# A change to a kernel

A Trainium2 kernel in raw Bass for eight cores. Each change is traced through the code before it is run; then its result is given, and at the end why.

## The inputs

From the reference program:

~~~python
D_MODEL = 1024
BATCH = 4
SEQ = 4096
DEPTH = 1
CTX_LEN = 256
GRID_W = 64
D_ATTN = 512
N_HEADS_A = 8
HEAD_DIM = D_ATTN // N_HEADS_A
D_CONV = D_MODEL - D_ATTN
CONV_WIDTH = 31
NA_ROWS = 8
NA_COLS = 16
Q_BLOCK_COLS = 16
K_BLOCK_COLS = Q_BLOCK_COLS + NA_COLS
D_FF = 2816
FFN_CONV_WIDTH = 3
EPS = 1e-6
ATTN_SCALE = HEAD_DIM ** -0.5
SPLITS = [D_ATTN, 2 * D_ATTN, 3 * D_ATTN, 3 * D_ATTN + D_CONV]
kernel_name = 'hybrid_natten_conformer_dit_layer'
def setup_inputs(seed: int = 0) -> dict:
    key = jax.random.key(seed)
    ks = jax.random.split(key, 20)
    D = D_MODEL
    n_in = 3 * D_ATTN + 2 * D_CONV
    def nrm(k, shape, scale):
        return jax.random.normal(k, shape, jnp.float32) * scale
    return {
        'x': nrm(ks[0], (BATCH, SEQ, D), 1.0),
        'c': nrm(ks[1], (BATCH, D), 1.0),
        'ctx': nrm(ks[2], (BATCH, CTX_LEN, D), 1.0),
        'c_ctx': nrm(ks[3], (D,), 1.0),
        'w_mod': nrm(ks[4], (DEPTH, D, 6 * D), D ** -0.5),
        'b_mod': nrm(ks[5], (DEPTH, 6 * D), 0.02),
        'g_norm1': 1.0 + nrm(ks[6], (DEPTH, D), 0.05),
        'w_in': nrm(ks[7], (DEPTH, D, n_in), D ** -0.5),
        'rpb': nrm(ks[8], (DEPTH, N_HEADS_A, 2 * NA_ROWS - 1, 2 * NA_COLS - 1), 0.5),
        'conv_w': nrm(ks[9], (DEPTH, CONV_WIDTH, D_CONV), CONV_WIDTH ** -0.5),
        'conv_b': nrm(ks[10], (DEPTH, D_CONV), 0.02),
        'ln_g': 1.0 + nrm(ks[11], (DEPTH, D_CONV), 0.05),
        'ln_b': nrm(ks[12], (DEPTH, D_CONV), 0.02),
        'w_out': nrm(ks[13], (DEPTH, D, D), D ** -0.5),
        'g_norm2': 1.0 + nrm(ks[14], (DEPTH, D), 0.05),
        'w_up': nrm(ks[15], (DEPTH, D, 2 * D_FF), D ** -0.5),
        'ffn_conv_w': nrm(ks[16], (DEPTH, FFN_CONV_WIDTH, 2 * D_FF), FFN_CONV_WIDTH ** -0.5),
        'ffn_conv_b': nrm(ks[17], (DEPTH, 2 * D_FF), 0.02),
        'w_down': nrm(ks[18], (DEPTH, D_FF, D), D_FF ** -0.5),
        'g_final': 1.0 + nrm(ks[19], (D,), 0.05),
    }
~~~

## The kernel

This version passes the check below. Parts that the changes do not touch are left out, as marked.

~~~python
import numpy as np
from contextlib import ExitStack
import concourse.bass as bass
import concourse.mybir as mybir
from concourse.bass_utils import run_bass_kernel_spmd
F32 = mybir.dt.float32
BF16 = mybir.dt.bfloat16
AF = mybir.ActivationFunctionType
ALU = mybir.AluOpType
D = 1024
NT = 19
NOWN = 16
NQ = 17
TOK = NT * 128
NQT = NQ * 128
DFF = 2816
NFC = 22
EPS = 1e-6
FF_GROUPS = [4, 4, 4, 4, 3, 3]
GSTART = [sum(FF_GROUPS[:i]) for i in range(6)]
GMAX = 4
FF_BLOCKS = [(0, 410), (410, 410), (820, 410), (1230, 410), (1640, 408)]
NTAB = 13
GROUPS = [(0, 2), (2, 4), (6, 4), (10, 4), (14, 3), (17, 2)]
GATES = (8, 9, 10, 11, 20, 21, 22, 23)
CN = 512
CBLOCKS = [(2048, 16)] + [(b * CN, CN) for b in range(4)]
UB = CN + 28
UW = 15 + NQT + 1
H2W = 2 + NOWN * 128
NFRONT = NT + 2
ETAB = [(h, t0, n) for h in range(8) for (t0, n) in ((0, 7), (7, 6))]
class Engine:
    def __init__(self, e):
        self.e = e
        self.seen = {}
    def wait_ge(self, sem, count):
        if count > self.seen.get(id(sem), 0):
            self.e.wait_ge(sem, count)
            self.seen[id(sem)] = count
class Region:
    def __init__(self, lo, hi):
        self.cur, self.hi = lo, hi
    def take(self, size):
        off = (self.cur + 31) // 32 * 32
        assert off + size <= self.hi, (off, size, self.hi)
        self.cur = off + size
        return off
def front_tiles(g):
    if g == len(GROUPS):
        return [NT, NT + 1]
    return list(range(GROUPS[g][0], GROUPS[g][0] + GROUPS[g][1]))
def group_of(i):
    return next(g for g in range(len(GROUPS) + 1) if i in front_tiles(g))
def nq_of(g):
    t0, n = GROUPS[g]
    return max(0, min(n * 128, (NQ - t0) * 128))
def schedule():
# ... lines 59 to 77 left out
        def tick():
            return later.pop(0) if later else []
        out += tick()
        for ch in range(4):
# ... lines 82 to 107 left out
    for t in range(NOWN):
        out += [("op", t), ("n2a", t + 1)]
        if t == 0:
            out += [("n2b", 0)]
        if t == 1:
            out += [("n2c", 0)]
        if t == 11:
            out += [("dscale", 0)]
        if t >= 1:
            out += [("n2b", t)]
        if t >= 3:
            out += [("n2c", t - 2)]
    out += [("n2b", 16), ("n2c", 14), ("n2c", 15), ("n2c", 16)]
    pend = []
    for gi, n in enumerate(FF_GROUPS):
        done = 0
        for bi, (o0, no) in enumerate(FF_BLOCKS):
            out += [("up", gi, bi, i) for i in range(n)]
            out += pend
            if bi == 0 and gi + 1 < len(FF_GROUPS):
                out += [("load", gi + 1)]
            if bi == 3 and gi + 1 < len(FF_GROUPS):
                out += [("dscale", gi + 1)]
            pend = [("down", gi, t) for t in range(done, (o0 + no) // 128)]
            done = (o0 + no) // 128
    out += pend + [("last",)]
    return out
def pv_steps(m):
    qt, h = m // 8, m % 8
    return [("pv", m)] + ([("ynorm", qt, h // 4)] if h in (3, 7) else []) + ([("yfin", qt - 1)] if h == 2 and qt else [])
def keys_of(qt):
    kts = list(range(max(0, qt - 2), max(qt + 2, 3) + 1))
    return kts, len(kts), 0 if qt == 0 else (4 if qt == 1 else 8)
def blocks_of_tile(t):
    return [bi for bi, (o0, no) in enumerate(FF_BLOCKS) if o0 < (t + 1) * 128 and o0 + no > t * 128]
def build():
    nc = bass.Bass("TRN2", target_bir_lowering=False)
    def din(name, shape):
        return nc.dram_tensor(name, list(shape), F32, kind="ExternalInput").ap()
# ... lines 147 to 168 left out
    out_d = nc.dram_tensor("out", [NOWN * 128, D], F32, kind="ExternalOutput").ap()
# ... lines 170 to 173 left out
    with ExitStack() as top:
        def sem(name):
            return top.enter_context(nc.semaphore(name))
        def sb(region, name, shape, dt):
            size = int(np.prod(shape[1:])) * (2 if dt == BF16 else 4)
            return nc.alloc_sbuf_tensor_at("sb_" + name, list(shape), dt, offset=region.take(size))
        LO, HI = 16512, 229344
        C_END = LO + 10752
        Y_END = C_END + 34816
        K_END = Y_END + 78400
        XM_END = Y_END + 65536
        H2_END = XM_END + 32800
        E_LO = HI - (26624 + 3584 + 64)
        W_LO = HI - (3 * GMAX * 2048 + 96)
# ... lines 188 to 195 left out
        gt2b = sb(r, "gt2b", [128, D], F32)
        fcw = sb(r, "fcw", [128, 44, 3], F32)
# ... lines 198 to 201 left out
        lngT = sb(r, "lngT", [128, 4], F32)
        lnbT = sb(r, "lnbT", [128, 4], F32)
        epsT = sb(r, "epsT", [128, 1], F32)
        r = Region(Y_END, K_END)
        kT = sb(r, "kT", [128, 4, TOK], BF16)
        qT = sb(r, "qT", [128, 4, NQT], BF16)
        vaug = sb(r, "vaug", [128, NT, 8 * 65], BF16)
        U_LO = (r.cur + 31) // 32 * 32
# ... lines 210 to 214 left out
        BST_LO = (r.cur + 31) // 32 * 32
# ... lines 216 to 258 left out
        xm = sb(r, "xm", [128, NOWN, D], F32)
# ... lines 260 to 262 left out
        wupg, wupv, wdn = [None, None], [None, None], [None, None]
        wupg[0] = sb(r, "wupg0", [128, 8, GMAX * 128], BF16)
        wupv[0] = sb(r, "wupv0", [128, 8, GMAX * 128], BF16)
        wdn[0] = sb(r, "wdn0", [128, GMAX, D], BF16)
# ... lines 267 to 274 left out
        wupv[1] = sb(r, "wupv1", [128, 8, GMAX * 128], BF16)
        wdn[1] = sb(r, "wdn1", [128, GMAX, D], BF16)
        gfb = sb(r, "gfb", [128, D], F32)
        ot = [sb(r, f"ot{i}", [128, D], F32) for i in range(3)]
        sq3 = sb(r, "sq3", [128, D], BF16)
        ssq3 = [sb(r, f"ssq3{i}", [128, 1], F32) for i in range(3)]
        rst3 = [sb(r, f"rst3{i}", [128, 1], F32) for i in range(3)]
        r = Region(C_END, Y_END)
        hid = sb(r, "hid", [128, GMAX, NOWN * 128], BF16)
        gl = [sb(r, f"gl{i}", [128, 412], F32) for i in range(2)]
        vl = [sb(r, f"vl{i}", [128, 412], F32) for i in range(2)]
        sl = [sb(r, f"sl{i}", [128, 412], F32) for i in range(2)]
        PSBIG = top.enter_context(nc.psum_tensor("psbig", [128, 8 * 512], F32))
        PS = [PSBIG[:, i * 512:(i + 1) * 512] for i in range(8)]
# ... lines 289 to 295 left out
        d_upg = [sem(f"d_upg{i}") for i in range(2)]
        d_upv = [sem(f"d_upv{i}") for i in range(2)]
        d_dn = [sem(f"d_dn{i}") for i in range(2)]
        d_ot = [sem(f"d_ot{i}") for i in range(3)]
        d_acc = [sem(f"d_acc{i}") for i in range(8)]
        p_mod, p_row, p_tr, p_k, p_q, p_g, p_a, p_v, p_kc, p_vc = [
            sem("p_" + n) for n in ("mod", "row", "tr", "k", "q", "g", "a", "v", "kc", "vc")]
        p_cv, p_s1, p_s2, p_qk, p_pv, p_fin, p_hx, p_op, p_n2, p_ug, p_uv, p_dn = [
            sem("p_" + n) for n in ("cv", "s1", "s2", "qk", "pv", "fin", "hx", "op", "n2", "ug", "uv", "dn")]
        a_c, a_cr, a_ssq, a_std, a_q, a_sg, a_v, a_etab = [
            sem("a_" + n) for n in ("c", "cr", "ssq", "std", "q", "sg", "v", "etab")]
        a_cv, a_sqb, a_rsd, a_yc, a_ex, a_ssq2, a_std2, a_xn2, a_hh = [
            sem("a_" + n) for n in ("cv", "sqb", "rsd", "yc", "ex", "ssq2", "std2", "xn2", "hh")]
        a_gl, a_vl, a_sl, a_ot, a_ssq3, a_std3 = [sem("a_" + n) for n in ("gl", "vl", "sl", "ot", "ssq3", "std3")]
        v_init, v_mod, v_A1, v_A2, v_gt, v_rst, v_xn, v_hm, v_h, v_k, v_u, v_kc, v_vc = [
            sem("v_" + n) for n in ("init", "mod", "A1", "A2", "gt", "rst", "xn", "hm", "h", "k", "u", "kc", "vc")]
        v_w4, v_cvb, v_ln, v_ws, v_qb, v_q0, v_pb, v_rec, v_on, v_yT = [
            sem("v_" + n) for n in ("w4", "cvb", "ln", "ws", "qb", "q0", "pb", "rec", "on", "yT")]
        v_h20, v_xh, v_xm, v_rst2, v_hm2, v_h2, v_ds = [sem("v_" + n) for n in ("h20", "xh", "xm", "rst2", "hm2", "h2", "ds")]
        v_g1, v_gl, v_v1, v_vl, v_ot, v_rst3, v_fin = [sem("v_" + n) for n in ("g1", "gl", "v1", "vl", "ot", "rst3", "fin")]
        g_qb, g_hid = sem("g_qb"), sem("g_hid")
        ORDER = schedule()
        NTH = {}
        TOTAL = {}
        for step in ORDER:
# ... lines 321 to 323 left out
        USES = []
        for step in ORDER:
# ... lines 326 to 329 left out
        EMPTIED = {"k": v_k, "q": a_q, "gate": a_sg, "u": v_u, "v": a_v, "kc": v_kc, "vc": v_vc}
        def proj_bank(use):
            n = USES.index(use)
            if n < 4:
                return PS[1 + n % 4], None, 0
            old = USES[n - 4]
            return PS[1 + n % 4], EMPTIED[old[0]], NTH[old if old[0] != "gate" else ("u",) + old[1:]]
        def h_buf(g):
            return hT[(g + 1) % 2]
        def last_read_h(g):
            return p_v, NTH[("v", GROUPS[g][0] + GROUPS[g][1] - 1)]
        def u4_landed(b):
            return 256 * (b // 2 + 1)
        def qk_banks(n):
            return ((0, 1), (2, 3), (6, 7))[n % 3]
        def down_banks(t):
            return 4 + (2 * t) % 4
        def up_nth(gi, bi):
            return NTH[("up", gi, bi, FF_GROUPS[gi] - 1)]
        TUP = TOTAL["up"]
        N_ACC = 5 * NOWN
        def acc_landed(m):
            return d_acc[m % 8], 16 * (m // 8 + 1)
        def pe():
            q, T = Engine(nc.tensor), nc.tensor
            def project(use, n, lhs, rhs, done):
                ps, emptied, count = proj_bank(use)
                if emptied is not None:
                    q.wait_ge(emptied, count)
                for kc in range(8):
                    mm = T.matmul(ps[:, 0:n], lhs(kc), rhs(kc), start=(kc == 0), stop=(kc == 7))
                mm.then_inc(done, 1)
            for step in ORDER:
                kind = step[0]
# ... lines 364 to 509 left out
                elif kind == "n2c":
# ... lines 511 to 516 left out
                    else:
# ... lines 518 to 521 left out
                        for kc in range(8):
                            mm = T.transpose(tps[:, kc * 128:(kc + 1) * 128], xn2[(i - 1) % 4][:, kc * 128:(kc + 1) * 128], ident[:])
                    mm.then_inc(p_n2, 1)
                elif kind == "up":
                    gi, bi, i = step[1:]
# ... lines 527 to 529 left out
                    if n < 2:
                        q.wait_ge(v_xm, NOWN)
                    q.wait_ge(v_h20, 1)
                    q.wait_ge(v_h2, min((o0 + no) // 128, NOWN - 1) + 1)
                    q.wait_ge(d_upg[s], 16 * (gi // 2 + 1))
                    if o0 + no == NOWN * 128:
                        q.wait_ge(a_hh, 8)
                    q.wait_ge(v_gl, n - 1)
                    for kc in range(8):
                        mm = T.matmul(PS[bg][:, 0:no + 2], wupg[s][:, kc, i * 128:(i + 1) * 128],
                                      h2T[:, kc, o0:o0 + no + 2], start=(kc == 0), stop=(kc == 7))
                    mm.then_inc(p_ug, 1)
                    q.wait_ge(d_upv[s], 16 * (gi // 2 + 1))
                    q.wait_ge(v_vl, n - 1)
                    for kc in range(8):
                        mm = T.matmul(PS[bg + 1][:, 0:no + 2], wupv[s][:, kc, i * 128:(i + 1) * 128],
                                      h2T[:, kc, o0:o0 + no + 2], start=(kc == 0), stop=(kc == 7))
                    mm.then_inc(p_uv, 1)
                elif kind == "down":
# ... lines 549 to 551 left out
                    if m < 2:
                        q.wait_ge(v_hm2, NOWN)
                    q.wait_ge(g_hid, up_nth(gi, blocks_of_tile(t)[-1]))
                    q.wait_ge(v_ds, gi + 1)
                    if m - 2 < N_ACC:
                        q.wait_ge(a_ot, m - 1)
                    else:
                        q.wait_ge(v_ot, m - 1 - N_ACC)
                    for half in range(2):
                        for i in range(n):
                            mm = T.matmul(PS[b0 + half][:, :], hid[:, i, t * 128:(t + 1) * 128],
                                          wdn[s][:, i, half * 512:(half + 1) * 512], start=(i == 0), stop=(i == n - 1))
                    mm.then_inc(p_dn, 1)
        def act():
            q, A = Engine(nc.scalar), nc.scalar
            q.wait_ge(d_c, 160)
            A.activation(ccb[:], cc[:], AF.Silu).then_inc(a_c, 1)
            A.activation(crep[:], cc[:, :, 0:1].broadcast_to([128, 8, 128]), AF.Silu).then_inc(a_cr, 1)
            for step in ORDER:
                kind = step[0]
                if kind == "norm":
                    i = step[1]
                    q.wait_ge(v_init, 2)
                    q.wait_ge(d_xt[i % 2], 16 * (i // 2 + 1))
                    A.activation(sqj[:], xt[i % 2][:], AF.Square, accum_out=ssq[i % 2][:]).then_inc(a_ssq, 1)
                    q.wait_ge(a_ssq, i + 1)
                    q.wait_ge(v_xn, i - 1)
                    A.activation(rst[i % 2][:], ssq[i % 2][:], AF.Sqrt, bias=epsT[:, 0:1], scale=1.0 / D).then_inc(a_std, 1)
                elif kind == "etab" and step[1] >= 1:
                    k = step[1] - 1
# ... lines 582 to 584 left out
                elif kind == "q":
                    g, ch = step[1:]
                    n, c0 = nq_of(g), GROUPS[g][0] * 128
                    q.wait_ge(p_q, NTH[step])
                    A.mul(qT[:, ch, c0:c0 + n], proj_bank(step)[0][:, 0:n], 0.125).then_inc(a_q, 1)
                elif kind == "u":
                    g, ch = step[1:]
                    n = nq_of(g)
                    q.wait_ge(p_g, NTH[step])
                    q.wait_ge(v_u, NTH[step] - 2)
                    A.activation(sg[ch % 2][:, 0:n], proj_bank(("gate", g, ch))[0][:, 0:n], AF.Sigmoid).then_inc(a_sg, 1)
                elif kind == "v":
                    t = step[1]
                    q.wait_ge(v_init, 3)
                    q.wait_ge(p_v, NTH[step])
                    A.copy(vaug[:, t, :].rearrange("p (h e) -> p h e", e=65)[:, :, 0:64],
                           proj_bank(step)[0].rearrange("p (h e) -> p h e", e=64)).then_inc(a_v, 1)
                elif kind == "conv":
# ... lines 603 to 606 left out
                    q.wait_ge(v_cvb, 4 * (b - 1) + c + 1)
                    A.activation(cv[:, c, 0:n], ps[:, 0:n], AF.Identity, bias=cbT[:, c:c + 1]).then_inc(a_cv, 1)
                    q.wait_ge(p_s2, b)
                    A.activation(sqb[:, c, 0:n], ps[:, 0:n], AF.Square, bias=cbT[:, c:c + 1]).then_inc(a_sqb, 1)
                elif kind == "convln":
                    b = step[1]
                    tok0, n = CBLOCKS[b]
                    q.wait_ge(v_ln, 12 * b + 3)
                    A.activation(rsd[:, 0:n], rsd[:, 0:n], AF.Sqrt, bias=epsT[:, 0:1]).then_inc(a_rsd, 1)
                    for c in range(4):
                        q.wait_ge(v_ln, 12 * b + 6 + 2 * c)
# ... lines 618 to 640 left out
                elif kind == "n2b":
# ... lines 642 to 645 left out
                    q.wait_ge(v_rst2, i + 1)
                    A.activation(xn2[k][0:npart, :], src, AF.Copy, scale=rst2[k][0:npart, 0:1]).then_inc(a_xn2, 1)
                elif kind == "n2c" and step[1] == 0:
                    q.wait_ge(p_n2, 1)
                    for kc in range(8):
                        A.activation(h2T[:, kc, H2W - 1:H2W], PS[7][:, kc:kc + 1], AF.Identity,
                                     bias=SH2[:, kc:kc + 1], scale=A2[:, kc:kc + 1]).then_inc(a_hh, 1)
                elif kind == "up":
                    gi, bi, i = step[1:]
# ... lines 655 to 657 left out
                    if n == 0:
                        q.wait_ge(p_op, NOWN)
                    A.activation(gl[k][:, 0:no], PS[2 * k][:, 1:1 + no], AF.Identity, bias=fcb[:, j:j + 1],
                                 scale=fcw[:, j, 1:2]).then_inc(a_gl, 1)
                    q.wait_ge(p_uv, n + 1)
                    q.wait_ge(g_hid, n - 1)
                    A.activation(vl[k][:, 0:no], PS[2 * k + 1][:, 1:1 + no], AF.Identity, bias=fcb[:, NFC + j:NFC + j + 1],
                                 scale=fcw[:, NFC + j, 1:2]).then_inc(a_vl, 1)
                    q.wait_ge(v_gl, n + 1)
                    A.activation(sl[k][:, 0:no], gl[k][:, 0:no], AF.Silu).then_inc(a_sl, 1)
                elif kind == "down":
                    gi, t = step[1:]
                    m = NTH[step] - 1
                    b0 = down_banks(t) * 512
                    if gi + 1 < len(FF_GROUPS):
                        q.wait_ge(p_dn, m + 1)
                        if m == 0:
                            q.wait_ge(p_n2, 17)
                        if m >= 3:
                            q.wait_ge(*acc_landed(m - 3))
                        A.copy(ot[m % 3][:], PSBIG[:, b0:b0 + 1024]).then_inc(a_ot, 1)
                    else:
                        q.wait_ge(v_ot, t + 1)
                        A.activation(sq3[:], ot[t % 3][:], AF.Square, accum_out=ssq3[t % 3][:]).then_inc(a_ssq3, 1)
                        q.wait_ge(a_ssq3, t + 1)
                        q.wait_ge(v_fin, t - 2)
                        A.activation(rst3[t % 3][:], ssq3[t % 3][:], AF.Sqrt, bias=epsT[:, 0:1], scale=1.0 / D).then_inc(a_std3, 1)
        def dve():
            q, V = Engine(nc.vector), nc.vector
            V.memset(ones[:], 1.0).then_inc(v_init, 1)
            V.memset(epsT[:], EPS).then_inc(v_init, 1)
            V.memset(vaug[:], 1.0).then_inc(v_init, 1)
            V.memset(vcaug[:], 1.0).then_inc(v_init, 1)
            V.memset(uT[:, :, 0:15], 0.0).then_inc(v_init, 1)
            def finish(t):
                q.wait_ge(a_std3, t + 1)
                V.reciprocal(rst3[t % 3][:], rst3[t % 3][:]).then_inc(v_rst3, 1)
                q.wait_ge(v_rst3, t + 1)
                q.wait_ge(d_gf, 16)
                V.scalar_tensor_tensor(ot[t % 3][:], ot[t % 3][:], rst3[t % 3][:, 0:1], gfb[:], ALU.mult, ALU.mult).then_inc(v_fin, 1)
            for step in ORDER:
                kind = step[0]
                if kind == "mod" and step[1] in GATES:
# ... lines 701 to 703 left out
                    q.wait_ge(p_row, n + 1)
                    V.tensor_tensor(dst[:, o:o + 256], PS[5][:, 0:256], dst[:, o:o + 256], ALU.add).then_inc(v_gt, 1)
                elif kind == "modA":
                    q.wait_ge(d_c, 160)
                    q.wait_ge(p_mod, 8)
                    V.tensor_tensor(modT[:, 0:16, :], PS[0][:, 0:32].rearrange("p (c t) -> p c t", t=2),
                                    bmT[:, 0:16].unsqueeze(2).broadcast_to([128, 16, 2]), ALU.add).then_inc(v_mod, 1)
                    q.wait_ge(v_mod, 1)
                    V.tensor_copy(SH1[:], modT[:, 0:8, :]).then_inc(v_mod, 1)
                    V.scalar_tensor_tensor(A1[:], modT[:, 8:16, :], 1.0, g1T[:].unsqueeze(2).broadcast_to([128, 8, 2]),
                                           ALU.add, ALU.mult).then_inc(v_A1, 1)
                elif kind == "modB":
                    q.wait_ge(p_mod, 24)
# ... lines 717 to 733 left out
                elif kind == "turn":
# ... lines 735 to 744 left out
                    q.wait_ge(v_hm, i + 1)
                    V.tensor_tensor(hv, hv, SH1[:, :, var:var + 1].broadcast_to([128, 8, 128]), ALU.add).then_inc(v_h, 1)
                elif kind == "k":
                    g, ch = step[1:]
                    n, c0 = GROUPS[g][1] * 128, GROUPS[g][0] * 128
                    q.wait_ge(p_k, NTH[step])
                    V.tensor_copy(kT[:, ch, c0:c0 + n], proj_bank(step)[0][:, 0:n]).then_inc(v_k, 1)
                elif kind == "u":
                    g, ch = step[1:]
                    n, c0 = nq_of(g), GROUPS[g][0] * 128
                    q.wait_ge(p_a, NTH[step])
                    q.wait_ge(a_sg, NTH[step])
                    V.tensor_tensor(uT[:, ch, 15 + c0:15 + c0 + n], proj_bank(step)[0][:, 0:n], sg[ch % 2][:, 0:n],
                                    ALU.mult).then_inc(v_u, 1)
                elif kind == "kc":
                    ch = step[1]
                    q.wait_ge(p_kc, ch + 1)
                    V.tensor_copy(kcT[:, ch, :], proj_bank(step)[0][:, 0:256]).then_inc(v_kc, 1)
                elif kind == "vc":
                    t = step[1]
                    q.wait_ge(v_init, 4)
                    q.wait_ge(p_vc, t + 1)
                    V.tensor_copy(vcaug[:, t, :].rearrange("p (h e) -> p h e", e=65)[:, :, 0:64],
                                  proj_bank(step)[0].rearrange("p (h e) -> p h e", e=64)).then_inc(v_vc, 1)
# ... lines 769 to 774 left out
                elif kind == "convln":
# ... lines 776 to 779 left out
                    q.wait_ge(p_s1, b + 1)
                    V.tensor_scalar(mean[:, 0:n], PS[2][:, 0:n], 1.0 / 512, None, ALU.mult).then_inc(v_ln, 1)
                    q.wait_ge(v_ln, s0 + 1)
                    V.tensor_tensor(rsd[:, 0:n], mean[:, 0:n], mean[:, 0:n], ALU.mult).then_inc(v_ln, 1)
                    q.wait_ge(v_ln, s0 + 2)
                    q.wait_ge(p_s2, b + 1)
# ... lines 786 to 836 left out
                elif kind == "op":
# ... lines 838 to 840 left out
                    q.wait_ge(p_op, t + 1)
                    V.tensor_tensor(xm[:, t, :], PSBIG[:, b0:b0 + 1024], xr[t % 3][:], ALU.add).then_inc(v_xm, 1)
                elif kind == "n2b":
                    i = step[1]
                    rs = rst2[(i + 3) % 4][0:(1 if i == 0 else 128), :]
                    q.wait_ge(a_std2, i + 1)
                    V.reciprocal(rs, rs).then_inc(v_rst2, 1)
                elif kind == "n2c" and step[1] >= 1:
                    i = step[1]
                    hv = h2T[:, :, 1 + (i - 1) * 128:1 + i * 128]
                    q.wait_ge(v_A2, 1)
                    q.wait_ge(p_n2, i + 1)
                    V.tensor_tensor(hv, PS[6 + (i + 1) % 2].bitcast(BF16)[:, 0:1024].rearrange("p (c t) -> p c t", t=128),
                                    A2[:].unsqueeze(2).broadcast_to([128, 8, 128]), ALU.mult).then_inc(v_hm2, 1)
                    q.wait_ge(v_hm2, i)
                    V.tensor_tensor(hv, hv, SH2[:].unsqueeze(2).broadcast_to([128, 8, 128]), ALU.add).then_inc(v_h2, 1)
                elif kind == "dscale":
                    gi = step[1]
                    n, s = FF_GROUPS[gi], gi % 2
                    q.wait_ge(d_dn[s], 16 * (gi // 2 + 1))
                    V.tensor_tensor(wdn[s][:, 0:n, :], wdn[s][:, 0:n, :], gt2b[:].unsqueeze(1).broadcast_to([128, n, D]),
                                    ALU.mult).then_inc(v_ds, 1)
                elif kind == "up":
                    gi, bi, i = step[1:]
                    n, j = NTH[step] - 1, GSTART[gi] + i
                    k, no = n % 2, FF_BLOCKS[bi][1]
                    for acc, ps, ch, first, half, full in ((gl[k], PS[2 * k], j, a_gl, v_g1, v_gl),
                                                           (vl[k], PS[2 * k + 1], NFC + j, a_vl, v_v1, v_vl)):
                        q.wait_ge(first, n + 1)
                        V.scalar_tensor_tensor(acc[:, 0:no], ps[:, 0:no], fcw[:, ch, 0:1], acc[:, 0:no], ALU.mult, ALU.add).then_inc(half, 1)
                        q.wait_ge(half, n + 1)
                        V.scalar_tensor_tensor(acc[:, 0:no], ps[:, 2:2 + no], fcw[:, ch, 2:3], acc[:, 0:no], ALU.mult, ALU.add).then_inc(full, 1)
                elif kind == "down" and step[1] + 1 == len(FF_GROUPS):
                    t = step[2]
                    b0 = down_banks(t) * 512
                    q.wait_ge(p_dn, NTH[step])
                    q.wait_ge(*acc_landed(4 * NOWN + t))
                    if t < 3:
                        q.wait_ge(*acc_landed(N_ACC - 3 + (t - N_ACC % 3) % 3))
                    else:
                        q.wait_ge(d_ot[t % 3], 16 * (t // 3))
                    V.tensor_tensor(ot[t % 3][:], PSBIG[:, b0:b0 + 1024], xm[:, t, :], ALU.add).then_inc(v_ot, 1)
                    if t >= 1:
                        finish(t - 1)
                elif kind == "last":
                    finish(NOWN - 1)
        def pool():
            q, G = Engine(nc.gpsimd), nc.gpsimd
            G.dma_start(out=ident[:], in_=ident_d).then_inc(d_id, 16)
            G.dma_start(out=id4[:], in_=id4_d).then_inc(d_g, 16)
            for b in range(2):
                G.dma_start(out=wm[b][:], in_=wmod_v[:, :, b * 256:(b + 1) * 256]).then_inc(d_wm[b], 16)
            for step in ORDER:
# ... lines 894 to 917 left out
                elif kind == "load":
# ... lines 919 to 923 left out
                    elif gi == 1:
                        q.wait_ge(p_n2, 17)
                        q.wait_ge(p_op, NOWN)
                    else:
                        q.wait_ge(p_uv, NTH[("up", gi - 2, 4, FF_GROUPS[gi - 2] - 1)])
                    G.dma_start(out=wupg[s][:, :, 0:n * 128], in_=wup_v[:, :, j0 * 128:(j0 + n) * 128]).then_inc(d_upg[s], 16)
                    G.dma_start(out=wupv[s][:, :, 0:n * 128], in_=wup_v[:, :, DFF + j0 * 128:DFF + (j0 + n) * 128]).then_inc(d_upv[s], 16)
                    if gi >= 2:
                        q.wait_ge(p_dn, NTH[("down", gi - 2, NOWN - 1)])
                    G.dma_start(out=wdn[s][:, 0:n, :],
                                in_=wdn_d[j0 * 128:(j0 + n) * 128, :].rearrange("(c p) n -> p c n", p=128)).then_inc(d_dn[s], 16)
                elif kind == "up":
                    gi, bi, i = step[1:]
                    n = NTH[step] - 1
                    k, (o0, no) = n % 2, FF_BLOCKS[bi]
                    q.wait_ge(a_sl, n + 1)
                    q.wait_ge(v_vl, n + 1)
                    if gi >= 1:
                        q.wait_ge(p_dn, NTH[("down", gi - 1, min((o0 + no - 1) // 128, NOWN - 1))])
                    else:
                        q.wait_ge(p_op, NOWN)
                    G.tensor_tensor(hid[:, i, o0:o0 + no], sl[k][:, 0:no], vl[k][:, 0:no], ALU.mult).then_inc(g_hid, 1)
                elif kind == "down" and step[1] + 1 < len(FF_GROUPS):
                    gi, t = step[1:]
                    m = NTH[step] - 1
                    landed, count = acc_landed(m)
                    q.wait_ge(a_ot, m + 1)
                    if gi >= 1:
                        q.wait_ge(*acc_landed(m - NOWN))
                    else:
                        q.wait_ge(a_xn2, t + 2)
                    G.dma_start(out=xm[:, t, :], in_=ot[m % 3][:], accum_op=ALU.add).then_inc(landed, 16)
        def sp():
            q, S = Engine(nc.sync), nc.sync
            for dst, src in ((fcw, fcw_d), (fcb, fcb_d), (cwT, cw_d), (cbT, cb_d), (lngT, lng_d), (lnbT, lnb_d),
                             (cc, c_d), (bmT, bmodT_d), (g1T, g1T_d), (g2T, g2T_d)):
                S.dma_start(out=dst[:], in_=src).then_inc(d_c, 16)
            for n, dst in enumerate((gt1b, gt2b)):
                S.dma_start(out=dst[:], in_=bmodG_d[n * D:(n + 1) * D].partition_broadcast(128)).then_inc(d_gt[n], 16)
            for step in ORDER:
                kind = step[0]
                if kind == "norm":
                    i = step[1]
                    src = x_d[i * 128:(i + 1) * 128, :] if i < NT else ctx_d[(i - NT) * 128:(i - NT + 1) * 128, :]
                    q.wait_ge(v_xn, i - 1)
                    S.dma_start(out=xt[i % 2][:], in_=src).then_inc(d_xt[i % 2], 16)
                elif kind == "conv" and step[2] == 0:
                    b = step[1]
                    tok0, n = CBLOCKS[b]
                    if b == 0:
                        q.wait_ge(v_init, 5)
                        q.wait_ge(v_u, TOTAL["u"])
                        q.wait_ge(v_A2, 1)
                        q.wait_ge(p_mod, 24)
                        q.wait_ge(p_vc, 2)
                    q.wait_ge(p_cv, 4 * (b - 1))
                    for j in range(4):
                        for sh in range(4):
                            S.dma_start(out=u4[b % 2][32 * sh:32 * sh + 32, :, j, 0:n + 28],
                                        in_=uT[32 * j:32 * j + 32, :, tok0 + sh:tok0 + sh + n + 28]).then_inc(d_u4[b % 2], 16)
                elif kind == "oh":
                    q.wait_ge(p_fin, NQ)
                    S.dma_start(out=xh[:], in_=x_d[2048:2049, :]).then_inc(d_xh, 16)
                elif kind == "op":
                    t = step[1]
                    q.wait_ge(v_xm, t - 2)
                    S.dma_start(out=xr[t % 3][:], in_=x_d[t * 128:(t + 1) * 128, :]).then_inc(d_xr[t % 3], 16)
                elif kind == "up" and step[1:] == (0, 0, 0):
                    q.wait_ge(p_op, NOWN)
                    q.wait_ge(p_n2, 17)
                    S.dma_start(out=gfb[:], in_=gfin_d.partition_broadcast(128)).then_inc(d_gf, 16)
                elif kind == "down" and step[1] + 1 == len(FF_GROUPS) and step[2] >= 1:
                    t = step[2] - 1
                    q.wait_ge(v_fin, t + 1)
                    S.dma_start(out=out_d[t * 128:(t + 1) * 128, :], in_=ot[t % 3][:]).then_inc(d_ot[t % 3], 16)
                elif kind == "last":
                    t = NOWN - 1
                    q.wait_ge(v_fin, t + 1)
                    S.dma_start(out=out_d[t * 128:(t + 1) * 128, :], in_=ot[t % 3][:]).then_inc(d_ot[t % 3], 16)
            for i in range(3):
                q.wait_ge(d_ot[i], 16 * ((NOWN - 1 - i) // 3 + 1))
        pe()
        act()
        dve()
# ... lines 1008 to 1010 left out
def _bias_tables(rpb, half):
    H = rpb.shape[0]
    ext = np.concatenate([rpb.reshape(H, -1), np.full((H, 1), -30000.0, np.float32)], axis=1)
    MASK = 15 * 31
# ... lines 1015 to 1017 left out
    for ti, (qt, kt) in enumerate(specs):
# ... lines 1019 to 1028 left out
        KR, R = np.meshgrid(krg, rg, indexing="ij")
        KC, C = np.meshgrid(kcg, cg, indexing="ij")
        RS = np.broadcast_to(rs[None, :], KR.shape)
        CS = np.broadcast_to(cs[None, :], KR.shape)
# ... lines 1033 to 1038 left out
def _colT(v, n):
    return np.ascontiguousarray(v.reshape(n, 128).T)
def make_in_maps(x, c, ctx, c_ctx, w_mod, b_mod, g_norm1, w_in, rpb, conv_w, conv_b, ln_g, ln_b,
# ... lines 1042 to 1045 left out
    shared = {
# ... lines 1047 to 1054 left out
        "ident4": np.ascontiguousarray(np.tile(np.eye(32, dtype=f), (4, 1))),
    }
    for core in range(8):
        b, half = core // 2, core % 2
# ... lines 1059 to 1072 left out
_NC_CACHE = {}
# ... lines 1074 to 1080 left out
    for core in range(8):
        b, half = core // 2, core % 2
# ... lines 1083 to 1089 left out
~~~

## The check

Each version is built for the chip and then run in the instruction-level simulator with its race detector on. The run must end, and the outputs must be finite and agree with the reference within bounds. A version can fail by a data race, a semaphore race, a deadlock, NaN or inf, wrong values, a read of memory that it has not written, or a refusal by the build. The simulator fills memory that was never written with NaN and refuses most reads of bytes that still belong to an earlier tile.

## Change 1, to the kernel above

~~~diff
--- before.py
+++ after.py
@@ -16,7 +16,7 @@
 DFF = 2816
 NFC = 22
 EPS = 1e-6
-FF_GROUPS = [4, 4, 4, 4, 3, 3]
+FF_GROUPS = [3, 3, 4, 4, 4, 4]
 GSTART = [sum(FF_GROUPS[:i]) for i in range(6)]
 GMAX = 4
 FF_BLOCKS = [(0, 410), (410, 410), (820, 410), (1230, 410), (1640, 408)]
@@ -111,8 +111,8 @@
             out += [("n2b", 0)]
         if t == 1:
             out += [("n2c", 0)]
-        if t == 11:
-            out += [("dscale", 0)]
+        if 9 <= t < 9 + FF_GROUPS[0]:
+            out += [("dscale", 0, t - 9)]
         if t >= 1:
             out += [("n2b", t)]
         if t >= 3:
@@ -120,14 +120,18 @@
     out += [("n2b", 16), ("n2c", 14), ("n2c", 15), ("n2c", 16)]
     pend = []
     for gi, n in enumerate(FF_GROUPS):
-        done = 0
+        done, more = 0, gi + 1 < len(FF_GROUPS)
+        scale = [("dscale", gi + 1, i) for i in range(FF_GROUPS[gi + 1])] if more else []
         for bi, (o0, no) in enumerate(FF_BLOCKS):
-            out += [("up", gi, bi, i) for i in range(n)]
+            for i in range(n):
+                out += [("up", gi, bi, i)]
+                if i >= 1:
+                    out += [pend.pop(0)] if pend else []
+                if bi >= 3 and scale:
+                    out += [scale.pop(0)]
             out += pend
-            if bi == 0 and gi + 1 < len(FF_GROUPS):
+            if bi == 0 and more:
                 out += [("load", gi + 1)]
-            if bi == 3 and gi + 1 < len(FF_GROUPS):
-                out += [("dscale", gi + 1)]
             pend = [("down", gi, t) for t in range(done, (o0 + no) // 128)]
             done = (o0 + no) // 128
     out += pend + [("last",)]
@@ -202,6 +206,7 @@
         lngT = sb(r, "lngT", [128, 4], F32)
         lnbT = sb(r, "lnbT", [128, 4], F32)
         epsT = sb(r, "epsT", [128, 1], F32)
+        mhalf = sb(r, "mhalf", [128, 1], F32)
         r = Region(Y_END, K_END)
         kT = sb(r, "kT", [128, 4, TOK], BF16)
         qT = sb(r, "qT", [128, 4, NQT], BF16)
@@ -275,7 +280,7 @@
         wupv[1] = sb(r, "wupv1", [128, 8, GMAX * 128], BF16)
         wdn[1] = sb(r, "wdn1", [128, GMAX, D], BF16)
         gfb = sb(r, "gfb", [128, D], F32)
-        ot = [sb(r, f"ot{i}", [128, D], F32) for i in range(3)]
+        v2 = [sb(r, f"v2{i}", [128, 412], F32) for i in range(2)]
         sq3 = sb(r, "sq3", [128, D], BF16)
         ssq3 = [sb(r, f"ssq3{i}", [128, 1], F32) for i in range(3)]
         rst3 = [sb(r, f"rst3{i}", [128, 1], F32) for i in range(3)]
@@ -296,8 +301,7 @@
         d_upg = [sem(f"d_upg{i}") for i in range(2)]
         d_upv = [sem(f"d_upv{i}") for i in range(2)]
         d_dn = [sem(f"d_dn{i}") for i in range(2)]
-        d_ot = [sem(f"d_ot{i}") for i in range(3)]
-        d_acc = [sem(f"d_acc{i}") for i in range(8)]
+        d_out = sem("d_out")
         p_mod, p_row, p_tr, p_k, p_q, p_g, p_a, p_v, p_kc, p_vc = [
             sem("p_" + n) for n in ("mod", "row", "tr", "k", "q", "g", "a", "v", "kc", "vc")]
         p_cv, p_s1, p_s2, p_qk, p_pv, p_fin, p_hx, p_op, p_n2, p_ug, p_uv, p_dn = [
@@ -306,14 +310,14 @@
             sem("a_" + n) for n in ("c", "cr", "ssq", "std", "q", "sg", "v", "etab")]
         a_cv, a_sqb, a_rsd, a_yc, a_ex, a_ssq2, a_std2, a_xn2, a_hh = [
             sem("a_" + n) for n in ("cv", "sqb", "rsd", "yc", "ex", "ssq2", "std2", "xn2", "hh")]
-        a_gl, a_vl, a_sl, a_ot, a_ssq3, a_std3 = [sem("a_" + n) for n in ("gl", "vl", "sl", "ot", "ssq3", "std3")]
+        a_gl, a_vl, a_v2, a_sl, a_ssq3 = [sem("a_" + n) for n in ("gl", "vl", "v2", "sl", "ssq3")]
         v_init, v_mod, v_A1, v_A2, v_gt, v_rst, v_xn, v_hm, v_h, v_k, v_u, v_kc, v_vc = [
             sem("v_" + n) for n in ("init", "mod", "A1", "A2", "gt", "rst", "xn", "hm", "h", "k", "u", "kc", "vc")]
         v_w4, v_cvb, v_ln, v_ws, v_qb, v_q0, v_pb, v_rec, v_on, v_yT = [
             sem("v_" + n) for n in ("w4", "cvb", "ln", "ws", "qb", "q0", "pb", "rec", "on", "yT")]
         v_h20, v_xh, v_xm, v_rst2, v_hm2, v_h2, v_ds = [sem("v_" + n) for n in ("h20", "xh", "xm", "rst2", "hm2", "h2", "ds")]
-        v_g1, v_gl, v_v1, v_vl, v_ot, v_rst3, v_fin = [sem("v_" + n) for n in ("g1", "gl", "v1", "vl", "ot", "rst3", "fin")]
-        g_qb, g_hid = sem("g_qb"), sem("g_hid")
+        v_g1, v_gl, v_vl, v_dn, v_fin = [sem("v_" + n) for n in ("g1", "gl", "vl", "dn", "fin")]
+        g_qb, g_va, g_hid, g_ms3, g_rst3 = [sem("g_" + n) for n in ("qb", "va", "hid", "ms3", "rst3")]
         ORDER = schedule()
         NTH = {}
         TOTAL = {}
@@ -347,9 +351,7 @@
         def up_nth(gi, bi):
             return NTH[("up", gi, bi, FF_GROUPS[gi] - 1)]
         TUP = TOTAL["up"]
-        N_ACC = 5 * NOWN
-        def acc_landed(m):
-            return d_acc[m % 8], 16 * (m // 8 + 1)
+        N_PART = (len(FF_GROUPS) - 1) * NOWN
         def pe():
             q, T = Engine(nc.tensor), nc.tensor
             def project(use, n, lhs, rhs, done):
@@ -541,6 +543,7 @@
                     mm.then_inc(p_ug, 1)
                     q.wait_ge(d_upv[s], 16 * (gi // 2 + 1))
                     q.wait_ge(v_vl, n - 1)
+                    q.wait_ge(a_v2, n - 1)
                     for kc in range(8):
                         mm = T.matmul(PS[bg + 1][:, 0:no + 2], wupv[s][:, kc, i * 128:(i + 1) * 128],
                                       h2T[:, kc, o0:o0 + no + 2], start=(kc == 0), stop=(kc == 7))
@@ -552,11 +555,8 @@
                     if m < 2:
                         q.wait_ge(v_hm2, NOWN)
                     q.wait_ge(g_hid, up_nth(gi, blocks_of_tile(t)[-1]))
-                    q.wait_ge(v_ds, gi + 1)
-                    if m - 2 < N_ACC:
-                        q.wait_ge(a_ot, m - 1)
-                    else:
-                        q.wait_ge(v_ot, m - 1 - N_ACC)
+                    q.wait_ge(v_ds, GSTART[gi] + n)
+                    q.wait_ge(v_dn, m - 1)
                     for half in range(2):
                         for i in range(n):
                             mm = T.matmul(PS[b0 + half][:, :], hid[:, i, t * 128:(t + 1) * 128],
@@ -595,7 +595,7 @@
                     A.activation(sg[ch % 2][:, 0:n], proj_bank(("gate", g, ch))[0][:, 0:n], AF.Sigmoid).then_inc(a_sg, 1)
                 elif kind == "v":
                     t = step[1]
-                    q.wait_ge(v_init, 3)
+                    q.wait_ge(v_init, 4)
                     q.wait_ge(p_v, NTH[step])
                     A.copy(vaug[:, t, :].rearrange("p (h e) -> p h e", e=65)[:, :, 0:64],
                            proj_bank(step)[0].rearrange("p (h e) -> p h e", e=64)).then_inc(a_v, 1)
@@ -663,38 +663,25 @@
                     q.wait_ge(g_hid, n - 1)
                     A.activation(vl[k][:, 0:no], PS[2 * k + 1][:, 1:1 + no], AF.Identity, bias=fcb[:, NFC + j:NFC + j + 1],
                                  scale=fcw[:, NFC + j, 1:2]).then_inc(a_vl, 1)
+                    A.mul(v2[k][:, 0:no], PS[2 * k + 1][:, 2:2 + no], fcw[:, NFC + j, 2:3]).then_inc(a_v2, 1)
                     q.wait_ge(v_gl, n + 1)
                     A.activation(sl[k][:, 0:no], gl[k][:, 0:no], AF.Silu).then_inc(a_sl, 1)
-                elif kind == "down":
-                    gi, t = step[1:]
-                    m = NTH[step] - 1
-                    b0 = down_banks(t) * 512
-                    if gi + 1 < len(FF_GROUPS):
-                        q.wait_ge(p_dn, m + 1)
-                        if m == 0:
-                            q.wait_ge(p_n2, 17)
-                        if m >= 3:
-                            q.wait_ge(*acc_landed(m - 3))
-                        A.copy(ot[m % 3][:], PSBIG[:, b0:b0 + 1024]).then_inc(a_ot, 1)
-                    else:
-                        q.wait_ge(v_ot, t + 1)
-                        A.activation(sq3[:], ot[t % 3][:], AF.Square, accum_out=ssq3[t % 3][:]).then_inc(a_ssq3, 1)
-                        q.wait_ge(a_ssq3, t + 1)
-                        q.wait_ge(v_fin, t - 2)
-                        A.activation(rst3[t % 3][:], ssq3[t % 3][:], AF.Sqrt, bias=epsT[:, 0:1], scale=1.0 / D).then_inc(a_std3, 1)
+                elif kind == "down" and step[1] + 1 == len(FF_GROUPS):
+                    t = step[2]
+                    q.wait_ge(v_dn, N_PART + t + 1)
+                    A.activation(sq3[:], xm[:, t, :], AF.Square, accum_out=ssq3[t % 3][:]).then_inc(a_ssq3, 1)
         def dve():
             q, V = Engine(nc.vector), nc.vector
             V.memset(ones[:], 1.0).then_inc(v_init, 1)
             V.memset(epsT[:], EPS).then_inc(v_init, 1)
+            V.memset(mhalf[:], -0.5).then_inc(v_init, 1)
             V.memset(vaug[:], 1.0).then_inc(v_init, 1)
             V.memset(vcaug[:], 1.0).then_inc(v_init, 1)
             V.memset(uT[:, :, 0:15], 0.0).then_inc(v_init, 1)
             def finish(t):
-                q.wait_ge(a_std3, t + 1)
-                V.reciprocal(rst3[t % 3][:], rst3[t % 3][:]).then_inc(v_rst3, 1)
-                q.wait_ge(v_rst3, t + 1)
+                q.wait_ge(g_rst3, t + 1)
                 q.wait_ge(d_gf, 16)
-                V.scalar_tensor_tensor(ot[t % 3][:], ot[t % 3][:], rst3[t % 3][:, 0:1], gfb[:], ALU.mult, ALU.mult).then_inc(v_fin, 1)
+                V.scalar_tensor_tensor(xm[:, t, :], xm[:, t, :], rst3[t % 3][:, 0:1], gfb[:], ALU.mult, ALU.mult).then_inc(v_fin, 1)
             for step in ORDER:
                 kind = step[0]
                 if kind == "mod" and step[1] in GATES:
@@ -762,7 +749,7 @@
                     V.tensor_copy(kcT[:, ch, :], proj_bank(step)[0][:, 0:256]).then_inc(v_kc, 1)
                 elif kind == "vc":
                     t = step[1]
-                    q.wait_ge(v_init, 4)
+                    q.wait_ge(v_init, 5)
                     q.wait_ge(p_vc, t + 1)
                     V.tensor_copy(vcaug[:, t, :].rearrange("p (h e) -> p h e", e=65)[:, :, 0:64],
                                   proj_bank(step)[0].rearrange("p (h e) -> p h e", e=64)).then_inc(v_vc, 1)
@@ -855,37 +842,41 @@
                     q.wait_ge(v_hm2, i)
                     V.tensor_tensor(hv, hv, SH2[:].unsqueeze(2).broadcast_to([128, 8, 128]), ALU.add).then_inc(v_h2, 1)
                 elif kind == "dscale":
-                    gi = step[1]
-                    n, s = FF_GROUPS[gi], gi % 2
+                    gi, i = step[1:]
+                    s = gi % 2
                     q.wait_ge(d_dn[s], 16 * (gi // 2 + 1))
-                    V.tensor_tensor(wdn[s][:, 0:n, :], wdn[s][:, 0:n, :], gt2b[:].unsqueeze(1).broadcast_to([128, n, D]),
-                                    ALU.mult).then_inc(v_ds, 1)
+                    V.tensor_tensor(wdn[s][:, i, :], wdn[s][:, i, :], gt2b[:], ALU.mult).then_inc(v_ds, 1)
                 elif kind == "up":
                     gi, bi, i = step[1:]
                     n, j = NTH[step] - 1, GSTART[gi] + i
                     k, no = n % 2, FF_BLOCKS[bi][1]
-                    for acc, ps, ch, first, half, full in ((gl[k], PS[2 * k], j, a_gl, v_g1, v_gl),
-                                                           (vl[k], PS[2 * k + 1], NFC + j, a_vl, v_v1, v_vl)):
-                        q.wait_ge(first, n + 1)
-                        V.scalar_tensor_tensor(acc[:, 0:no], ps[:, 0:no], fcw[:, ch, 0:1], acc[:, 0:no], ALU.mult, ALU.add).then_inc(half, 1)
-                        q.wait_ge(half, n + 1)
-                        V.scalar_tensor_tensor(acc[:, 0:no], ps[:, 2:2 + no], fcw[:, ch, 2:3], acc[:, 0:no], ALU.mult, ALU.add).then_inc(full, 1)
-                elif kind == "down" and step[1] + 1 == len(FF_GROUPS):
-                    t = step[2]
+                    q.wait_ge(a_gl, n + 1)
+                    V.scalar_tensor_tensor(gl[k][:, 0:no], PS[2 * k][:, 0:no], fcw[:, j, 0:1], gl[k][:, 0:no],
+                                           ALU.mult, ALU.add).then_inc(v_g1, 1)
+                    q.wait_ge(v_g1, n + 1)
+                    V.scalar_tensor_tensor(gl[k][:, 0:no], PS[2 * k][:, 2:2 + no], fcw[:, j, 2:3], gl[k][:, 0:no],
+                                           ALU.mult, ALU.add).then_inc(v_gl, 1)
+                    q.wait_ge(a_vl, n + 1)
+                    V.scalar_tensor_tensor(vl[k][:, 0:no], PS[2 * k + 1][:, 0:no], fcw[:, NFC + j, 0:1], vl[k][:, 0:no],
+                                           ALU.mult, ALU.add).then_inc(v_vl, 1)
+                elif kind == "down":
+                    gi, t = step[1:]
                     b0 = down_banks(t) * 512
                     q.wait_ge(p_dn, NTH[step])
-                    q.wait_ge(*acc_landed(4 * NOWN + t))
-                    if t < 3:
-                        q.wait_ge(*acc_landed(N_ACC - 3 + (t - N_ACC % 3) % 3))
-                    else:
-                        q.wait_ge(d_ot[t % 3], 16 * (t // 3))
-                    V.tensor_tensor(ot[t % 3][:], PSBIG[:, b0:b0 + 1024], xm[:, t, :], ALU.add).then_inc(v_ot, 1)
-                    if t >= 1:
-                        finish(t - 1)
+                    V.tensor_tensor(xm[:, t, :], PSBIG[:, b0:b0 + 1024], xm[:, t, :], ALU.add).then_inc(v_dn, 1)
+                    if gi + 1 == len(FF_GROUPS) and t >= 2:
+                        finish(t - 2)
                 elif kind == "last":
+                    finish(NOWN - 2)
                     finish(NOWN - 1)
         def pool():
             q, G = Engine(nc.gpsimd), nc.gpsimd
+            def rstd3(t):
+                q.wait_ge(a_ssq3, t + 1)
+                q.wait_ge(v_fin, t - 2)
+                G.tensor_scalar(rst3[t % 3][:], ssq3[t % 3][:], 1.0 / D, EPS, ALU.mult, ALU.add).then_inc(g_ms3, 1)
+                q.wait_ge(g_ms3, t + 1)
+                G.tensor_tensor(rst3[t % 3][:], rst3[t % 3][:], mhalf[:], ALU.pow).then_inc(g_rst3, 1)
             G.dma_start(out=ident[:], in_=ident_d).then_inc(d_id, 16)
             G.dma_start(out=id4[:], in_=id4_d).then_inc(d_g, 16)
             for b in range(2):
@@ -936,25 +927,27 @@
                     gi, bi, i = step[1:]
                     n = NTH[step] - 1
                     k, (o0, no) = n % 2, FF_BLOCKS[bi]
+                    q.wait_ge(v_vl, n + 1)
+                    q.wait_ge(a_v2, n + 1)
+                    G.tensor_tensor(vl[k][:, 0:no], vl[k][:, 0:no], v2[k][:, 0:no], ALU.add).then_inc(g_va, 1)
+                    q.wait_ge(g_va, n + 1)
                     q.wait_ge(a_sl, n + 1)
-                    q.wait_ge(v_vl, n + 1)
                     if gi >= 1:
                         q.wait_ge(p_dn, NTH[("down", gi - 1, min((o0 + no - 1) // 128, NOWN - 1))])
                     else:
                         q.wait_ge(p_op, NOWN)
                     G.tensor_tensor(hid[:, i, o0:o0 + no], sl[k][:, 0:no], vl[k][:, 0:no], ALU.mult).then_inc(g_hid, 1)
-                elif kind == "down" and step[1] + 1 < len(FF_GROUPS):
-                    gi, t = step[1:]
-                    m = NTH[step] - 1
-                    landed, count = acc_landed(m)
-                    q.wait_ge(a_ot, m + 1)
-                    if gi >= 1:
-                        q.wait_ge(*acc_landed(m - NOWN))
-                    else:
-                        q.wait_ge(a_xn2, t + 2)
-                    G.dma_start(out=xm[:, t, :], in_=ot[m % 3][:], accum_op=ALU.add).then_inc(landed, 16)
+                elif kind == "down" and step[1] + 1 == len(FF_GROUPS):
+                    t = step[2]
+                    if t >= 1:
+                        rstd3(t - 1)
+                elif kind == "last":
+                    rstd3(NOWN - 1)
         def sp():
             q, S = Engine(nc.sync), nc.sync
+            def store(t):
+                q.wait_ge(v_fin, t + 1)
+                S.dma_start(out=out_d[t * 128:(t + 1) * 128, :], in_=xm[:, t, :]).then_inc(d_out, 16)
             for dst, src in ((fcw, fcw_d), (fcb, fcb_d), (cwT, cw_d), (cbT, cb_d), (lngT, lng_d), (lnbT, lnb_d),
                              (cc, c_d), (bmT, bmodT_d), (g1T, g1T_d), (g2T, g2T_d)):
                 S.dma_start(out=dst[:], in_=src).then_inc(d_c, 16)
@@ -971,7 +964,7 @@
                     b = step[1]
                     tok0, n = CBLOCKS[b]
                     if b == 0:
-                        q.wait_ge(v_init, 5)
+                        q.wait_ge(v_init, 6)
                         q.wait_ge(v_u, TOTAL["u"])
                         q.wait_ge(v_A2, 1)
                         q.wait_ge(p_mod, 24)
@@ -992,16 +985,12 @@
                     q.wait_ge(p_op, NOWN)
                     q.wait_ge(p_n2, 17)
                     S.dma_start(out=gfb[:], in_=gfin_d.partition_broadcast(128)).then_inc(d_gf, 16)
-                elif kind == "down" and step[1] + 1 == len(FF_GROUPS) and step[2] >= 1:
-                    t = step[2] - 1
-                    q.wait_ge(v_fin, t + 1)
-                    S.dma_start(out=out_d[t * 128:(t + 1) * 128, :], in_=ot[t % 3][:]).then_inc(d_ot[t % 3], 16)
+                elif kind == "down" and step[1] + 1 == len(FF_GROUPS) and step[2] >= 2:
+                    store(step[2] - 2)
                 elif kind == "last":
-                    t = NOWN - 1
-                    q.wait_ge(v_fin, t + 1)
-                    S.dma_start(out=out_d[t * 128:(t + 1) * 128, :], in_=ot[t % 3][:]).then_inc(d_ot[t % 3], 16)
-            for i in range(3):
-                q.wait_ge(d_ot[i], 16 * ((NOWN - 1 - i) // 3 + 1))
+                    store(NOWN - 2)
+                    store(NOWN - 1)
+            q.wait_ge(d_out, 16 * NOWN)
         pe()
         act()
         dve()
~~~

### Trace

1. The hunks, in order.
 - `FF_GROUPS` becomes `[3, 3, 4, 4, 4, 4]`. GSTART becomes 0, 3, 6, 10, 14, 18.
 - `schedule`: `dscale` is split per chunk, and `down` steps are interleaved with `up` steps.
 - `mhalf` [128,1] F32 is added to the constant region.
 - The three `ot` tiles go. Two `v2` tiles [128,412] F32 take their place.
 - Semaphores: `d_ot`, `d_acc`, `a_ot`, `a_std3`, `v_v1`, `v_ot`, `v_rst3` go; `d_out`, `a_v2`, `v_dn`, `g_va`, `g_ms3`, `g_rst3` come.
 - PE: `up` gains `a_v2`; `down` waits on per-chunk `v_ds` and on `v_dn`.
 - ACT: a second read of `PS[2 * k + 1]` into `v2`; partial-sum copies go; the square reads `xm`.
 - DVE: one value-side tap instead of two; every `down` adds PSUM into `xm`; `finish` works in `xm`.
 - Pool: adds `v2` into `vl` and computes the reciprocal root with `pow`; the accumulating DMAs go.
 - SP: stores from `xm` on one semaphore.
 - `v_init` thresholds move.

2. Group sizes and loops. 3+3+4+4+4+4 = 22 = NFC, and no size exceeds GMAX. In group 0, `bi` = 3 pops three scales for group 1. In group 1, `bi` = 3 pops three and `bi` = 4 pops the fourth for group 2. Groups 2 to 4 pop four at `bi` = 3. Scale steps therefore run 0..21 in order, and `q.wait_ge(v_ds, GSTART[gi] + n)` asks 3, 6, 10, 14, 18, 22, which matches. Before group gi's `load`, `out += pend` flushes the rest of downs 12..15 of gi-1, so the wait on `p_dn` in that load points backwards.

3. Could moving the first scale from t = 11 to t = 9 deadlock? It waits `d_dn[0]` ≥ 16. The loop over t is printed whole and contains no `load`, so load 0 is placed earlier; its own waits and part of `schedule` are left out. Printed waits show no cycle.

4. `v_init`. Order is now ones 1, epsT 2, mhalf 3, vaug 4, vcaug 5, uT 6. The waits 2, 4, 5 and 6 fit their readers. Pool reads `mhalf` with no `v_init` wait: is that ordered? ACT passed `v_init` ≥ 4 before `a_ssq3`, and Pool waits `a_ssq3`. Closed.

5. `v2` lies in memory used by earlier phases. `ot` had waits on `p_n2` 17; what replaces them? ACT's first `v2` write follows `q.wait_ge(p_op, NOWN)` and `p_uv` ≥ 1. PE reached that after all `n2c` steps, and the Trainium skill's TensorE page says matmuls complete in program order. PE also waited `v_xm` 16 there, so residual tiles read by DVE are free. Two `v2` tiles need about 3.3 KiB against 12 KiB freed.

6. `xm` accumulation. DVE `down` m waits `p_dn` m+1; PE had waited `v_dn` ≥ m-1. The same row was last written 16 downs earlier, so that write is covered. For gi = 0 PE waited `v_xm` 16. Could ACT still read `xm` for norm 2? PE's first down waits `v_hm2` 16, which needs `p_n2` 17, hence transposes of every `xn2`. The waits inside that PE step are partly left out, but the transposes consume the data ACT made.

7. Down banks. Tile t uses 4,5 or 6,7. Job m reuses the pair of m-2 and waits `v_dn` ≥ m-1, which is exactly the DVE read of m-2. Job 1 uses the pair freed by norm 2; job 0 uses the pair freed by DVE's `v_xm` adds, for which PE had waited `v_xm` 16. Nothing is left open.

8. Tail. For t = 3: ACT rewrites `ssq3[0]` after `v_dn` ≥ 84. DVE issued down 3 after `finish(0)`, which waited `g_rst3` 1, so Pool had read `ssq3[0]`. Pool rewrites `rst3[0]` after `q.wait_ge(v_fin, t - 2)` = 1. `finish(t-2)` needs `rstd3(t-2)`, issued by Pool at step t-1, so no forward wait exists; at the end `rstd3(15)` precedes `finish(15)`. SP stores after `v_fin` t+1, and nothing writes that `xm` row again. `d_out` is waited only at 256, the sum of all 16 stores.

9. Is `ALU.pow` legal in `G.tensor_tensor`? Operands are [128,1] F32 in SBUF, the base is mean square plus EPS, positive. The Trainium skill does not say whether Pool has this op, so a small refusal risk stays. `A.mul` with a [P,1] scale matches the pointer scale that ACT activations already take here.

10. The value-side buffers. `v2[k]` is written by ACT after `g_hid` ≥ n-1, so Pool's use n-2 is over. Pool adds after `v_vl` and `a_v2`, waits `g_va`, then multiplies. PE rewrites bank 2k+1 after `v_vl` and `a_v2` reach n-1. No overwrite of these buffers is left unordered.

11. The readers of bank 2k+1 among themselves. For n = 0 the bank is 1. ACT issues `A.activation(vl[k]...).then_inc(a_vl, 1)` and directly afterwards `A.mul(v2[k][:, 0:no], PS[2 * k + 1][:, 2:2 + no], ...)`. DVE does `q.wait_ge(a_vl, n + 1)` and then reads `PS[2 * k + 1][:, 0:no]`. Does anything order the DVE read with the `v2` read? DVE never waits on `a_v2`. ACT waits `v_gl` only after `v2`, and never waits `v_vl` before it. So `a_vl` = 1 releases both reads of bank 1 on all four quadrants.

12. Can the two really meet? After the gate bank, PE needs 8 matmuls of 412 columns, about 1.4 µs at the warm clock, before `p_uv`. DVE's two gate taps take about 0.55 µs each after `a_gl`. When ACT starts `vl` on a late `p_uv`, DVE is already standing at `a_vl`; both reads then start together, each about half a microsecond long. The same holds for n = 1 (bank 3), mid-run n = 50, and n = 109 (bank 3).

13. Is a read against a read harmless? The Trainium skill's PSUM page counts ScalarE-read with VectorE-read on one bank × quadrant as `PSUM_COLLISION`, even at disjoint columns, and says colliding reads return wrong data. The earlier form had one ACT read per value bank, finished before DVE's reads by `a_vl`; the added `A.mul` lost that protection. Whether the race detector flags two reads is not printed, so this is the chief uncertainty.

14. Weighing. Counts, buffers, deadlock and the tail close. The unordered pair on bank 2k+1 is met at the first `up` step and recurs in all 110; `pow` legality is a lesser risk. The likeliest failure is a PSUM bank conflict between ACT's `v2` read and DVE's `vl` tap. Should the detector treat two reads as harmless, the version would pass.

Verdict before the run: it fails with a data race (chance of passing: 42 in 100).

### Result

The version failed with a data race.

~~~text
PsumBankConflict: PSUM bank conflict (core 0): DVE READ(psbig) and the earlier Activation READ(psbig) both use PSUM bank 1, partitions 0-31, and nothing orders them: the earlier instruction is Activation instruction #382 and engine DVE is only synchronized with Activation instructions through #381.
Prior Instruction I-9192 : ACT Activation out=[dt.float32@sb_v20_136_set:[[412, 128], [1, 410]]] in=[dt.float32@psbig_set+514:[[4096, 128], [1, 410]], 0, dt.float32@sb_fcw_51_set+68:[[132, 128], [1, 1]], 0] func=ActivationFunctionType.Identity  update:S[a_v2]++1
Current Instruction I-11285 : DVE TensorScalarPtr out=[dt.float32@sb_vl0_148_set:[[412, 128], [1, 410]]] in=[dt.float32@psbig_set+512:[[4096, 128], [1, 410]], dt.float32@sb_fcw_51_set+66:[[132, 128], [1, 1]], dt.float32@sb_vl0_148_set:[[412, 128], [1, 410]]] op0=AluOpType.mult reverse0=False op1=AluOpType.add reverse1=False apply_transpose=False is_tensor_scalar_addr=False is_scalar_tensor_tensor=True is_tensor_tensor_scan=False negate_second_output=False  update:S[v_vl]++1
~~~

## Trying a fix

Step 11 already found this fault. Activation #382 is the `A.mul` into `v2[0]`, updating `a_v2`; #381 is what DVE's wait on `a_vl` covers. DVE's `vl[0]` tap therefore shares bank 1 unordered with that read. The repair must make the tap wait for `a_v2` at `n + 1` too.

~~~diff
--- before.py
+++ after.py
@@ -858,4 +858,5 @@
                                            ALU.mult, ALU.add).then_inc(v_gl, 1)
                     q.wait_ge(a_vl, n + 1)
+                    q.wait_ge(a_v2, n + 1)
                     V.scalar_tensor_tensor(vl[k][:, 0:no], PS[2 * k + 1][:, 0:no], fcw[:, NFC + j, 0:1], vl[k][:, 0:no],
                                            ALU.mult, ALU.add).then_inc(v_vl, 1)
~~~

Each `up` increments `a_v2` once, and ACT issues that `A.mul` before it waits on `v_gl`, so the new wait needs nothing later from DVE and covers both values of `k`. The gate bank is already ordered by `a_gl`. What could still show is a fault hidden until now: successive ACT writes of `sq3` no longer have an `a_ssq3` wait between them, and Pool's `ALU.pow` might be refused or inaccurate. Both seem less likely than a pass. Chance of passing: 86 in 100.

The patched version failed with a data race.

~~~text
RaceCondition: Single-core race (core 0)
WRITE(sb_sq3_138) without proper synchronization with prior op WRITE(sb_sq3_138) which is Activation instruction #831, but this WRITE is only synchronized with Activation instructions through #830.
Prior Instruction I-10089 : ACT Activation out=[dt.bfloat16@sb_sq3_138_set:[[1024, 128], [1, 1024]], dt.float32@sb_ssq32_141_set:[[1, 128], [1, 1]]] in=[dt.float32@sb_xm_111_set+11264:[[16384, 128], [1, 1024]], 0, 1, 0] func=ActivationFunctionType.Square  update:S[a_ssq3]++1
Current Instruction I-10091 : ACT Activation out=[dt.bfloat16@sb_sq3_138_set:[[1024, 128], [1, 1024]], dt.float32@sb_ssq30_139_set:[[1, 128], [1, 1]]] in=[dt.float32@sb_xm_111_set+12288:[[16384, 128], [1, 1024]], 0, 1, 0] func=ActivationFunctionType.Square  update:S[a_ssq3]++1
~~~

### A second try, on top of the first

The bank conflict is gone, so the first cause was right; a fault it hid now shows. Prior #831 reads `sb_xm` at 11264, row 11, and the current write reads 12288, row 12. Both squares write all of `sq3`. ACT waits for `v_dn` of down 12, which DVE issues after `finish(10)`, so that proves only #830, square 10. Earlier last-group downs have an `up` between them, whose `a_gl` shows DVE the previous square; downs 12 to 15 have none. The change dropped the ACT wait on `a_ssq3` that followed each square. Square t must wait for t earlier counts. Waiting before the square also spares the engine a stop directly after it. `ssq3` and `rst3` rotate by three; ACT's wait on `v_dn` orders the reuse of `ssq3`, and `v_fin` that of `rst3`.

~~~diff
--- before.py
+++ after.py
@@ -670,4 +670,5 @@
                     t = step[2]
                     q.wait_ge(v_dn, N_PART + t + 1)
+                    q.wait_ge(a_ssq3, t)
                     A.activation(sq3[:], xm[:, t, :], AF.Square, accum_out=ssq3[t % 3][:]).then_inc(a_ssq3, 1)
         def dve():
~~~

Square t waits for the t increments of squares 0 to t - 1, all issued earlier by ACT, so no deadlock can arise, and every pair of `sq3` writes is ordered, the last four included. The simulator had already come to square 12, so most of the tail has run. The remaining rows repeat the same waits. What is left is the value check, in which Pool's `ALU.pow` and the new sum order first count. Chance of passing: 93 in 100.

The patched version passed the check.

The patches cure both faults: every value tap waits for both bank reads, every square for the last. Given up: the tap's overlap with `A.mul`, and back-to-back squares. Try 2 misreads "proves only #830, square 10": `finish(10)` comes after the add of down 12. #830 is the `sl` Silu of the last `up`, covered through `a_sl`, `g_hid` and `p_dn`. The patched version was not run on a chip.

## Why change 1 failed

The rule for the first fault is in the message and on the Trainium skill's PSUM page: two engines may not use one bank and quadrant at once, two reads included. The page measured ScalarE-read against VectorE-read raising `PSUM_COLLISION`, with mostly wrong data, so a chip can return wrong data when the reads overlap; this kernel was not run on one. In the kernel before change 1 ACT read each value bank once, and `a_vl` marked the end of that read.

The rule for the second is the detector's: two compute instructions off TensorE that write the same bytes must be ordered by a wait, direct or through other engines, or by an explicit drain, even when one engine makes both. Before change 1 `q.wait_ge(a_ssq3, t + 1)` gave it. Without it, the wait on `v_dn` for Square 12 brings `finish(9)` from DVE and, through PE's wait on `g_hid`, the Silu of the last `up`. ACT issues Square 11 after that Silu, so neither path covers it. No printed line reads `sq3`, so the order of its writes changes no printed result: the second patch adds a real wait that meets the detector's rule, but nothing printed shows that a chip would give wrong values without it.

The trace in hindsight. The forecast of the first fault was right. Step 11 decided it: DVE never waits on `a_v2`, so `a_vl` releases both reads of bank 1.

Step 14 is false in "Counts, buffers, deadlock and the tail close": each Square rewrites the single `sq3`, and step 8 did not look at it. The first try's run met that fault. Through `finish(t - 3)` the `v_dn` wait of Square t proves `a_ssq3` only to t - 2. Up to Square 11 an `up` between the downs covered the rest.

The result settles step 13's doubt: the detector flags two reads. The patched version keeps Pool's `pow` and passes, so step 9's refusal risk fell in build and simulator. Step 3 rested partly on left-out schedule lines, step 6 on left-out PE waits.

To carry over. When a second read of a PSUM bank is added on one engine, check that waits order it, in either direction, against every access of another engine to the same bank and quadrant, since two reads there also conflict; a wait on the earlier read's semaphore does not cover the added one. When a wait is dropped, check every buffer it ordered, a scratch tile that one engine rewrites included.
